# Computing the SSD decay factors from clamped gaps on ScalarE, with the handoff to VectorE and the stored cumulative-decay column

A Trainium2 kernel in raw Bass, reviewed for correctness before it was run.

## The reference

~~~python
import math
import jax, jax.numpy as jnp
from jax import lax
import numpy as np
D_MODEL = 1024
BATCH = 1
SEQ = 256
DEPTH = 2
DEC_BATCH = 8
DEC_SEQ = 4
PAST_LEN = 2048
PAGE_SIZE = 128
N_EVEN = (DEPTH + 1) // 2
N_ODD = DEPTH // 2
CHUNK = 128
EPS = 1e-6
A_HEADS = 4
A_DK = 128
A_DV = 256
A_WIDTH = A_HEADS * A_DV
B_HEADS = 16
B_HEADDIM = 64
B_WIDTH = B_HEADS * B_HEADDIM
B_GROUPS = 2
B_STATE = 128
B_CONV = 4
B_CONV_DIM = B_WIDTH + 2 * B_GROUPS * B_STATE
C_HEADS = 8
C_DK = 128
C_DV = 256
C_WIDTH = C_HEADS * C_DV
ROPE_BASE = 10000.0
D_FF = 2816
FFN_CONV = 3
A_IN = 2 * A_HEADS * A_DK + A_WIDTH + 2 * A_HEADS + A_WIDTH
B_IN = B_WIDTH + B_CONV_DIM + B_HEADS
EVEN_IN = A_IN + B_IN
EVEN_MIX = A_WIDTH + B_WIDTH
ODD_IN = 2 * C_HEADS * C_DK + 2 * C_WIDTH
kernel_name = 'mlstm_ssd_retention_convffn_hybrid_step'
def rmsnorm(x, g):
    xf = x.astype(jnp.float32)
    y = xf * lax.rsqrt(jnp.mean(xf * xf, axis=-1, keepdims=True) + EPS)
    return (y * g.astype(jnp.float32)).astype(x.dtype)
def head_norm(h, g):
    mu = jnp.mean(h, axis=-1, keepdims=True)
    hc = h - mu
    y = hc * lax.rsqrt(jnp.mean(hc * hc, axis=-1, keepdims=True) + EPS)
    return y.reshape(h.shape[0], h.shape[1], -1) * g.astype(jnp.float32)
def causal_dwconv(x, buf, w, b):
    width = w.shape[0]
    T = x.shape[1]
    xx = jnp.concatenate([buf.astype(x.dtype), x], axis=1)
    y = b + xx[:, 0:T] * w[0]
    for j in range(1, width):
        y = y + xx[:, j:j + T] * w[j]
    return y, xx[:, T:]
def rope(x, pos):
    half = x.shape[-1] // 2
    inv = ROPE_BASE ** (-jnp.arange(half, dtype=jnp.float32) / half)
    ang = pos.astype(jnp.float32)[:, None] * inv[None, :]
    cos = jnp.cos(ang)[None, :, None, :]
    sin = jnp.sin(ang)[None, :, None, :]
    x = x.astype(jnp.float32)
    x1, x2 = x[..., :half], x[..., half:]
    return jnp.concatenate([x1 * cos - x2 * sin, x1 * sin + x2 * cos], axis=-1)
def _chunks(a, L):
    b, t = a.shape[0], a.shape[1]
    return jnp.swapaxes(a.reshape((b, t // L, L) + a.shape[2:]), 0, 1)
def _unchunks(a):
    a = jnp.swapaxes(a, 0, 1)
    return a.reshape((a.shape[0], a.shape[1] * a.shape[2]) + a.shape[3:])
def mlstm_chunked(q, k, v, i_pre, f_pre, C0, n0, m0):
    f32 = jnp.float32
    T = q.shape[1]
    L = math.gcd(T, CHUNK)
    q = q.astype(f32)
    k = k.astype(f32) * (A_DK ** -0.5)
    v = v.astype(f32)
    log_i = i_pre.astype(f32)
    log_f = jax.nn.log_sigmoid(f_pre.astype(f32))
    causal = jnp.tril(jnp.ones((L, L), dtype=bool))
    def step(carry, inp):
        C, n, m = carry
        qc, kc, vc, li, lf = inp
        b = jnp.swapaxes(jnp.cumsum(lf, axis=1), 1, 2)
        li = jnp.swapaxes(li, 1, 2)
        logw = jnp.where(causal, b[..., :, None] - b[..., None, :] + li[..., None, :], -jnp.inf)
        log_prev = b + m[..., None]
        m_t = jnp.maximum(log_prev, jnp.max(logw, axis=-1))
        w_in = jnp.exp(logw - m_t[..., None])
        w_prev = jnp.exp(log_prev - m_t)
        s = jnp.einsum('blhd,bshd->bhls', qc, kc) * w_in
        num = jnp.einsum('bhls,bshv->bhlv', s, vc) + jnp.einsum('blhd,bhdv->bhlv', qc, C) * w_prev[..., None]
        den = jnp.sum(s, axis=-1) + jnp.einsum('blhd,bhd->bhl', qc, n) * w_prev
        h = num / jnp.maximum(jnp.abs(den), jnp.exp(-m_t))[..., None]
        b_last = b[..., -1]
        log_g = b_last[..., None] - b + li
        m_new = jnp.maximum(b_last + m, jnp.max(log_g, axis=-1))
        g = jnp.swapaxes(jnp.exp(log_g - m_new[..., None]), 1, 2)[..., None]
        decay = jnp.exp(b_last + m - m_new)
        C_new = C * decay[..., None, None] + jnp.einsum('bshd,bshv->bhdv', kc * g, vc)
        n_new = n * decay[..., None] + jnp.sum(kc * g, axis=1)
        return (C_new, n_new, m_new), jnp.swapaxes(h, 1, 2)
    xs = (_chunks(q, L), _chunks(k, L), _chunks(v, L), _chunks(log_i, L), _chunks(log_f, L))
    (C, n, m), h = lax.scan(step, (C0.astype(f32), n0.astype(f32), m0.astype(f32)), xs)
    return _unchunks(h), C, n, m
def ssd_chunked(x, Bm, Cm, dt, A, h0):
    f32 = jnp.float32
    bsz, T = x.shape[0], x.shape[1]
    L = math.gcd(T, CHUNK)
    E = B_HEADS // B_GROUPS
    x = x.astype(f32).reshape(bsz, T, B_GROUPS, E, B_HEADDIM)
    dt = dt.astype(f32).reshape(bsz, T, B_GROUPS, E)
    a = dt * A.astype(f32).reshape(B_GROUPS, E)
    Bm = Bm.astype(f32)
    Cm = Cm.astype(f32)
    causal = jnp.tril(jnp.ones((L, L), dtype=bool))
    def step(S, inp):
        xc, bc, cc, dtc, ac = inp
        acum = jnp.cumsum(ac, axis=1)
        at = jnp.moveaxis(acum, 1, -1)
        seg = at[..., :, None] - at[..., None, :]
        decay = jnp.where(causal, jnp.exp(jnp.where(causal, seg, 0.0)), 0.0)
        cb = jnp.einsum('blgn,bsgn->bgls', cc, bc)
        M = cb[:, :, None] * decay * jnp.moveaxis(dtc, 1, -1)[..., None, :]
        y = jnp.einsum('bgels,bsgep->blgep', M, xc)
        y = y + jnp.einsum('blgn,bgepn->blgep', cc, S) * jnp.exp(acum)[..., None]
        a_last = acum[:, -1]
        w = jnp.exp(a_last[:, None] - acum) * dtc
        S_new = S * jnp.exp(a_last)[..., None, None] + jnp.einsum('bsgep,bsgn->bgepn', xc * w[..., None], bc)
        return S_new, y
    S0 = h0.astype(f32).reshape(bsz, B_GROUPS, E, B_HEADDIM, B_STATE)
    xs = (_chunks(x, L), _chunks(Bm, L), _chunks(Cm, L), _chunks(dt, L), _chunks(a, L))
    S, y = lax.scan(step, S0, xs)
    return _unchunks(y).reshape(bsz, T, B_HEADS, B_HEADDIM), S.reshape(bsz, B_HEADS, B_HEADDIM, B_STATE)
def retention_chunked(q, k, v, S0):
    f32 = jnp.float32
    T = q.shape[1]
    L = math.gcd(T, CHUNK)
    k = k * (C_DK ** -0.5)
    v = v.astype(f32)
    log_gamma = jnp.log1p(-jnp.exp2(-5.0 - jnp.arange(C_HEADS, dtype=f32)))
    idx = jnp.arange(L, dtype=f32)
    diff = idx[:, None] - idx[None, :]
    intra = jnp.where(diff >= 0, jnp.exp(log_gamma[:, None, None] * jnp.maximum(diff, 0.0)), 0.0)
    cross = jnp.exp(log_gamma[:, None] * (idx + 1.0)).T[:, :, None]
    into = jnp.exp(log_gamma[:, None] * (L - 1.0 - idx)).T[:, :, None]
    chunk_decay = jnp.exp(log_gamma * L)
    def step(S, inp):
        qc, kc, vc = inp
        s = jnp.einsum('blhd,bshd->bhls', qc, kc) * intra
        o = jnp.einsum('bhls,bshv->blhv', s, vc) + jnp.einsum('blhd,bhdv->blhv', qc, S) * cross
        S_new = S * chunk_decay[:, None, None] + jnp.einsum('bshd,bshv->bhdv', kc * into, vc)
        return S_new, o
    S, o = lax.scan(step, S0.astype(f32), (_chunks(q, L), _chunks(k, L), _chunks(v, L)))
    return _unchunks(o), S
def even_mixer(h, C0, n0, m0, conv0, ssm0, w_in, ig_b, fg_b, a_norm_g, conv_w, conv_b,
               dt_bias, A_log, D_skip, b_norm_g, w_out):
    f32 = jnp.float32
    bsz, T, _ = h.shape
    p = h @ w_in
    sizes = [A_HEADS * A_DK, A_HEADS * A_DK, A_WIDTH, A_HEADS, A_HEADS, A_WIDTH, B_WIDTH, B_CONV_DIM, B_HEADS]
    q, k, v, ig, fg, og, z, xbc, dt = jnp.split(p, np.cumsum(sizes)[:-1].tolist(), axis=-1)
    ha, C, n, m = mlstm_chunked(q.reshape(bsz, T, A_HEADS, A_DK), k.reshape(bsz, T, A_HEADS, A_DK),
                                v.reshape(bsz, T, A_HEADS, A_DV), ig + ig_b, fg + fg_b, C0, n0, m0)
    ya = head_norm(ha, a_norm_g) * jax.nn.sigmoid(og.astype(f32))
    xbc, conv_new = causal_dwconv(xbc, conv0, conv_w, conv_b)
    xbc = jax.nn.silu(xbc.astype(f32))
    xs, Bm, Cm = jnp.split(xbc, [B_WIDTH, B_WIDTH + B_GROUPS * B_STATE], axis=-1)
    xs = xs.reshape(bsz, T, B_HEADS, B_HEADDIM)
    dt = jax.nn.softplus(dt.astype(f32) + dt_bias)
    A = -jnp.exp(A_log.astype(f32))
    yb, ssm = ssd_chunked(xs, Bm.reshape(bsz, T, B_GROUPS, B_STATE), Cm.reshape(bsz, T, B_GROUPS, B_STATE), dt, A, ssm0)
    yb = (yb + D_skip.astype(f32)[:, None] * xs).reshape(bsz, T, B_WIDTH) * jax.nn.silu(z.astype(f32))
    yg = yb.reshape(bsz, T, B_GROUPS, -1)
    yg = yg * lax.rsqrt(jnp.mean(yg * yg, axis=-1, keepdims=True) + EPS)
    yb = yg.reshape(bsz, T, B_WIDTH) * b_norm_g.astype(f32)
    out = jnp.concatenate([ya, yb], axis=-1).astype(h.dtype) @ w_out
    return out, C, n, m, conv_new, ssm
def odd_mixer(h, pos, S0, w_in, norm_g, w_out):
    f32 = jnp.float32
    bsz, T, _ = h.shape
    p = h @ w_in
    q, k, v, g = jnp.split(p, [C_HEADS * C_DK, 2 * C_HEADS * C_DK, 2 * C_HEADS * C_DK + C_WIDTH], axis=-1)
    q = rope(q.reshape(bsz, T, C_HEADS, C_DK), pos)
    k = rope(k.reshape(bsz, T, C_HEADS, C_DK), pos)
    o, S = retention_chunked(q, k, v.reshape(bsz, T, C_HEADS, C_DV), S0)
    y = head_norm(o, norm_g) * jax.nn.silu(g.astype(f32))
    return y.astype(h.dtype) @ w_out, S
def conv_ffn(h, buf, w_up, conv_w, conv_b, w_down):
    u = h @ w_up
    u, buf_new = causal_dwconv(u, buf, conv_w, conv_b)
    gate, val = jnp.split(u, 2, axis=-1)
    return (jax.nn.silu(gate) * val) @ w_down, buf_new
def trunk(x, pos, st_C, st_n, st_m, st_conv, st_h, st_S, st_f,
          norm_mix_g, norm_ffn_g, norm_final_g,
          even_w_in, mlstm_igate_b, mlstm_fgate_b, mlstm_norm_g, ssd_conv_w, ssd_conv_b,
          ssd_dt_bias, ssd_A_log, ssd_D, ssd_norm_g, even_w_out,
          odd_w_in, ret_norm_g, odd_w_out,
          ffn_w_up, ffn_conv_w, ffn_conv_b, ffn_w_down):
    nC, nn_, nm, nconv, nh, nS, nf = [], [], [], [], [], [], []
    for layer in range(DEPTH):
        j = layer // 2
        h = rmsnorm(x, norm_mix_g[layer])
        if layer % 2 == 0:
            mix, C, n, m, cv, hs = even_mixer(h, st_C[j], st_n[j], st_m[j], st_conv[j], st_h[j],
                                              even_w_in[j], mlstm_igate_b[j], mlstm_fgate_b[j], mlstm_norm_g[j],
                                              ssd_conv_w[j], ssd_conv_b[j], ssd_dt_bias[j], ssd_A_log[j],
                                              ssd_D[j], ssd_norm_g[j], even_w_out[j])
            nC.append(C); nn_.append(n); nm.append(m); nconv.append(cv); nh.append(hs)
        else:
            mix, S = odd_mixer(h, pos, st_S[j], odd_w_in[j], ret_norm_g[j], odd_w_out[j])
            nS.append(S)
        x = x + mix.astype(x.dtype)
        f, fb = conv_ffn(rmsnorm(x, norm_ffn_g[layer]), st_f[layer], ffn_w_up[layer],
                         ffn_conv_w[layer], ffn_conv_b[layer], ffn_w_down[layer])
        nf.append(fb)
        x = x + f.astype(x.dtype)
    y = rmsnorm(x, norm_final_g)
    new_state = (jnp.stack(nC).astype(st_C.dtype), jnp.stack(nn_).astype(st_n.dtype),
                 jnp.stack(nm).astype(st_m.dtype), jnp.stack(nconv).astype(st_conv.dtype),
                 jnp.stack(nh).astype(st_h.dtype), jnp.stack(nS).astype(st_S.dtype),
                 jnp.stack(nf).astype(st_f.dtype))
    return y, new_state
def _fresh(s, bsz):
    return jnp.zeros((s.shape[0], bsz) + s.shape[2:], s.dtype)
def setup_inputs(seed: int = 0) -> dict:
    key = jax.random.key(seed)
    ks = iter(jax.random.split(key, 48))
    f32 = jnp.float32
    def nrm(shape, scale):
        return jax.random.normal(next(ks), shape, f32) * scale
    def gain(shape):
        return 1.0 + nrm(shape, 0.02)
    x_prompt = nrm((BATCH, SEQ, D_MODEL), 1.0)
    x_sample = nrm((DEC_BATCH, DEC_SEQ, D_MODEL), 1.0)
    state_mlstm_C = nrm((N_EVEN, DEC_BATCH, A_HEADS, A_DK, A_DV), 0.05)
    state_mlstm_n = nrm((N_EVEN, DEC_BATCH, A_HEADS, A_DK), 0.05)
    state_mlstm_m = nrm((N_EVEN, DEC_BATCH, A_HEADS), 0.5)
    state_ssd_conv = nrm((N_EVEN, DEC_BATCH, B_CONV - 1, B_CONV_DIM), 1.0)
    state_ssd_h = nrm((N_EVEN, DEC_BATCH, B_HEADS, B_HEADDIM, B_STATE), 0.1)
    state_ret_S = nrm((N_ODD, DEC_BATCH, C_HEADS, C_DK, C_DV), 0.1)
    state_ffn_conv = nrm((DEPTH, DEC_BATCH, FFN_CONV - 1, 2 * D_FF), 1.0)
    norm_mix_g = gain((DEPTH, D_MODEL))
    norm_ffn_g = gain((DEPTH, D_MODEL))
    norm_final_g = gain((D_MODEL,))
    even_w_in = nrm((N_EVEN, D_MODEL, EVEN_IN), D_MODEL ** -0.5)
    mlstm_igate_b = nrm((N_EVEN, A_HEADS), 0.1)
    mlstm_fgate_b = jnp.linspace(3.0, 6.0, A_HEADS, dtype=f32)[None, :] + nrm((N_EVEN, A_HEADS), 0.1)
    mlstm_norm_g = gain((N_EVEN, A_WIDTH))
    ssd_conv_w = nrm((N_EVEN, B_CONV, B_CONV_DIM), B_CONV ** -0.5)
    ssd_conv_b = nrm((N_EVEN, B_CONV_DIM), 0.02)
    dt0 = jnp.exp(jax.random.uniform(next(ks), (N_EVEN, B_HEADS), f32, math.log(1e-3), math.log(1e-1)))
    ssd_dt_bias = dt0 + jnp.log(-jnp.expm1(-dt0))
    ssd_A_log = jnp.log(jax.random.uniform(next(ks), (N_EVEN, B_HEADS), f32, 1.0, 16.0))
    ssd_D = gain((N_EVEN, B_HEADS))
    ssd_norm_g = gain((N_EVEN, B_WIDTH))
    even_w_out = nrm((N_EVEN, EVEN_MIX, D_MODEL), EVEN_MIX ** -0.5)
    odd_w_in = nrm((N_ODD, D_MODEL, ODD_IN), D_MODEL ** -0.5)
    ret_norm_g = gain((N_ODD, C_WIDTH))
    odd_w_out = nrm((N_ODD, C_WIDTH, D_MODEL), C_WIDTH ** -0.5)
    ffn_w_up = nrm((DEPTH, D_MODEL, 2 * D_FF), D_MODEL ** -0.5)
    ffn_conv_w = nrm((DEPTH, FFN_CONV, 2 * D_FF), FFN_CONV ** -0.5)
    ffn_conv_b = nrm((DEPTH, 2 * D_FF), 0.02)
    ffn_w_down = nrm((DEPTH, D_FF, D_MODEL), D_FF ** -0.5)
    return {'x_prompt': x_prompt, 'x_sample': x_sample,
            'state_mlstm_C': state_mlstm_C, 'state_mlstm_n': state_mlstm_n, 'state_mlstm_m': state_mlstm_m,
            'state_ssd_conv': state_ssd_conv, 'state_ssd_h': state_ssd_h, 'state_ret_S': state_ret_S,
            'state_ffn_conv': state_ffn_conv,
            'norm_mix_g': norm_mix_g, 'norm_ffn_g': norm_ffn_g, 'norm_final_g': norm_final_g,
            'even_w_in': even_w_in, 'mlstm_igate_b': mlstm_igate_b, 'mlstm_fgate_b': mlstm_fgate_b,
            'mlstm_norm_g': mlstm_norm_g, 'ssd_conv_w': ssd_conv_w, 'ssd_conv_b': ssd_conv_b,
            'ssd_dt_bias': ssd_dt_bias, 'ssd_A_log': ssd_A_log, 'ssd_D': ssd_D, 'ssd_norm_g': ssd_norm_g,
            'even_w_out': even_w_out,
            'odd_w_in': odd_w_in, 'ret_norm_g': ret_norm_g, 'odd_w_out': odd_w_out,
            'ffn_w_up': ffn_w_up, 'ffn_conv_w': ffn_conv_w, 'ffn_conv_b': ffn_conv_b, 'ffn_w_down': ffn_w_down}
def reference(x_prompt, x_sample, state_mlstm_C, state_mlstm_n, state_mlstm_m, state_ssd_conv, state_ssd_h,
              state_ret_S, state_ffn_conv, norm_mix_g, norm_ffn_g, norm_final_g,
              even_w_in, mlstm_igate_b, mlstm_fgate_b, mlstm_norm_g, ssd_conv_w, ssd_conv_b,
              ssd_dt_bias, ssd_A_log, ssd_D, ssd_norm_g, even_w_out,
              odd_w_in, ret_norm_g, odd_w_out,
              ffn_w_up, ffn_conv_w, ffn_conv_b, ffn_w_down):
    weights = (norm_mix_g, norm_ffn_g, norm_final_g,
               even_w_in, mlstm_igate_b, mlstm_fgate_b, mlstm_norm_g, ssd_conv_w, ssd_conv_b,
               ssd_dt_bias, ssd_A_log, ssd_D, ssd_norm_g, even_w_out,
               odd_w_in, ret_norm_g, odd_w_out,
               ffn_w_up, ffn_conv_w, ffn_conv_b, ffn_w_down)
    bsz = x_prompt.shape[0]
    pos_prompt = jnp.arange(x_prompt.shape[1], dtype=jnp.int32)
    pos_sample = PAST_LEN + jnp.arange(x_sample.shape[1], dtype=jnp.int32)
    y_prompt, (p_C, p_n, p_m, p_conv, p_h, p_S, p_f) = trunk(
        x_prompt, pos_prompt,
        _fresh(state_mlstm_C, bsz), _fresh(state_mlstm_n, bsz), _fresh(state_mlstm_m, bsz),
        _fresh(state_ssd_conv, bsz), _fresh(state_ssd_h, bsz), _fresh(state_ret_S, bsz),
        _fresh(state_ffn_conv, bsz), *weights)
    y_sample, (s_C, s_n, s_m, s_conv, s_h, s_S, s_f) = trunk(
        x_sample, pos_sample, state_mlstm_C, state_mlstm_n, state_mlstm_m, state_ssd_conv, state_ssd_h,
        state_ret_S, state_ffn_conv, *weights)
    return (y_prompt, y_sample, p_C, p_n, p_m, p_conv, p_h, p_S, p_f, s_C, s_n, s_m, s_conv, s_h, s_S, s_f)
_drawn_inputs = setup_inputs
def setup_inputs(seed=0):
    import zlib
    import numpy as np
    out = dict(_drawn_inputs(seed))
    spreads = {}
    factors = {'norm_final_g': 2.818,
     'mlstm_norm_g': 6.515,
     'ssd_D': 5.523,
     'ssd_norm_g': 3.252,
     'ret_norm_g': 6.859,
     'ffn_conv_b': 2.97}
    for name, (base, spread) in spreads.items():
        noise = np.random.default_rng([zlib.crc32(name.encode()), seed]).standard_normal(out[name].shape)
        drawn = base * np.exp(spread * noise) if base else spread * noise
        out[name] = __import__('jax').numpy.asarray(drawn.astype(out[name].dtype))
    for name, factor in factors.items():
        out[name] = (out[name] * factor).astype(out[name].dtype)
    return out
~~~

## The kernel before

This version produced NaN or inf:

~~~text
NonfiniteError: dt.float32@bank7_set:[[512, 128], [1, 256]]_acted has 58 nonfinite elements, 0.177001953125%
~~~

Parts that the change does not touch are left out, as marked.

~~~python
import math
from contextlib import ExitStack
import numpy as np
import concourse.bass as bass
from concourse import mybir
F32 = mybir.dt.float32
F32R = mybir.dt.float32r
ALU = mybir.AluOpType
ACT = mybir.ActivationFunctionType
P = 128
D = 1024
KD = D // P
TP, NB, TS = 256, 8, 4
NS = NB * TS
T = TP + NS
EPS = 1e-6
AH, AV = 4, 256
CH, CV = 8, 256
BH, BP, BG = 16, 64, 2
HG = BH // BG
GW = HG * BP
KSCALE = P ** -0.5
FF = 2816
KF = FF // P
XB = 12
W1, W2 = 3, 2
CHUNK = 8
RING = 4
PAIRS, SI0 = BH // 2, 3
LATE = ((0, 1, 2), (3, 4, 5), (6, 7))
TOGETHER = {"a": 1, "r": 2}
DECAY_DVE = (1, 4)
WARM = 8
SLOTS = 5
SSLOTS = 11
BLK = 2 * P + P + NS
HUGE = 3e38
MASKED = ((slice(0, P), slice(0, TP + P)), (slice(0, NS), slice(TP + P, BLK)))
LOG_GAMMA = [math.log1p(-2.0 ** (-5.0 - h)) for h in range(CH)]
XORDER = (8, 9, 10, 11, 0, 1, 2, 3, 4, 5, 6, 7)
EVEN = [("q", i) for i in range(AH)] + [("gates", 0)] + [("k", i) for i in range(AH)]
for _n in range(4):
    EVEN += [("v", 2 * _n), ("v", 2 * _n + 1), ("xbc", _n)]
for _h in range(AH):
    EVEN += [("xbc", 4 + 2 * _h), ("xbc", 5 + 2 * _h), ("og", 2 * _h), ("og", 2 * _h + 1)]
EVEN += [("z", i) for i in range(8)]
BODY, FILL = 21, 37
ODD = [("rq", i) for i in range(CH)] + [("rk", i) for i in range(CH)] + [("rv", 0), ("rv", 1), ("rg", 0)]
for _h in range(CH - 1):
    ODD += [("rv", 2 * _h + 2), ("rv", 2 * _h + 3), ("rg", 2 * _h + 1), ("rg", 2 * _h + 2)]
ODD += [("rg", 15)]
LEAD = 2 * CH + 3
UP = [("up", i) for i in range(2 * KF)]
OUT = [("out", i) for i in range(KD)]
PHASES = [("even", EVEN, KD), ("even_out", OUT, 16), ("up0", UP, KD), ("down0", OUT, KF),
          ("odd", ODD, KD), ("odd_out", OUT, 16), ("up1", UP, KD), ("down1", OUT, KF)]
def plan_tiles():
    tiles, start, at = [], {}, 0
    for phase, kinds, k in PHASES:
        start[phase] = len(tiles)
        for n, (kind, i) in enumerate(kinds):
# ... lines 62 to 68 left out
TILES, START, CHUNKS = plan_tiles()
# ... lines 70 to 76 left out
def parts():
    t = 0
    while t < len(TILES):
        K = TILES[t][3]
# ... lines 81 to 88 left out
JOBS, BEFORE, BANK, CLAIMS = [], {}, {}, []
RINGS = {"mix": (4, 5, 6, 7), "five": (3, 4, 5, 6, 7)}
def plan_banks():
# ... lines 92 to 167 left out
    turned_back("a", AH - 1, "five")
    for i in range(PAIRS):
        for h in (2 * i + 2, 2 * i + 3):
            if h < BH:
# ... lines 172 to 199 left out
    O = START["odd"]
# ... lines 201 to 237 left out
EARLY_STATES, LATE_STATES = (1, 3), (5, 7)
VALUE = [START["even"] + n for n, (kind, _) in enumerate(EVEN) if kind == "v"]
GATES = START["even"] + EVEN.index(("gates", 0))
# ... lines 241 to 248 left out
JOB = {name: n for n, (name, _) in enumerate(JOBS)}
JOB_EMPTIED = [1 + sum(by == JOBS[n][1] for _, by in JOBS[:n]) for n in range(len(JOBS))]
CONSTS = {}
# ... lines 252 to 256 left out
CONST_W = _at
VECS = {}
# ... lines 259 to 264 left out
VEC_W = _at
CHUNK_READ = {}
# ... lines 267 to 274 left out
E_OUT, R_IN, R_OUT = (place(START[_p], 0)[0] for _p in ("even_out", "odd", "odd_out"))
def build(nc, xin, wts, consts, starts, vecs, sconv, fconv, c_in, r_in, h_in,
          y_out, c_out, cp_out, m_out, sconv_out, h_out, hp_out, r_out, rp_out, f_out):
    ctx = ExitStack()
    with ctx:
        words = nc.sbuf_bytes_remaining // 4 - 32
        at0 = nc.sbuf_base
        ctx.enter_context(nc.sbuf_tensor("arena", [P, words], F32))
# ... lines 283 to 317 left out
        HH = ffn.take("HH", [P, KF, T], F32R)
        HL = ffn.take("HL", [P, KF, T], F32R)
        att = Area(conv.at)
        E = att.take("E", [P, 2, BLK])
        Sp = att.take("Sp", [P, 2, BLK])
        qTm = att.take("qTm", [P, 2, NB, NS])
        kg = att.take("kg", [P, 2, 2, P])
# ... lines 325 to 356 left out
        zT = even.take("zT", [P, 8, T])
        cols = even.take("cols", [P, 3, 2 * P])
        adec = even.take("adec", [P, AH, NB])
        sdec = even.take("sdec", [P, NB, BH])
        rowS = even.take("rowS", [P, BLK], F32R)
        cbm0 = even.take("cbm0", [P, BLK])
        identR = even.take("identR", [P, P], F32R)
        foldR = even.take("foldR", [P, NS], F32R)
        drop = nc.alloc_sbuf_tensor_at("drop", [P, BLK], F32R, offset=at_cst + 4 * CONSTS["drop"][0])
        rsm = even.take("rsm", [P, 6, 16])
        rw = Area(conv.at)
        slab = rw.take("slab", [P, 2, T])
        rows = rw.take("rows", [P, 9, T])
        nM = rw.take("nM", [P, T])
        ac = rw.take("ac", [P, T])
        dg = rw.take("dg", [P, NB, BH])
        resets = rw.take("resets", [P, 2, T])
# ... lines 374 to 387 left out
        at_cbm1 = (sd.at + 31) // 32 * 32
        assert at_cbm1 + 4 * BLK <= att.at
        cbm = [cbm0[:], nc.alloc_sbuf_tensor_at("cbm1", [P, BLK], F32, offset=at_cbm1)[:]]
        pst = nc.alloc_sbuf_tensor_at("pst", [P, 2, GW], F32, offset=at_sst)
        sd = Area(at_sst)
        rst2 = nc.alloc_sbuf_tensor_at("rst2", [P, BG, T], F32, offset=at_sst + 4 * 2 * GW)
        E2 = sd.take("E2", [P, 4, BLK])
        assert sd.at <= at_fout
        odd = Area(att.at)
# ... lines 397 to 417 left out
        banks = [ctx.enter_context(nc.psum_tensor(f"bank{i}", [P, 512], F32)) for i in range(8)]
        def mb(name):
            return banks[BANK[name]]
        def sem(name):
            return ctx.enter_context(nc.semaphore(name))
        resets_in, kgm_ready, cm_ready = sem("resets_in"), sem("kgm_ready"), sem("cm_ready")
        x_in = [sem(f"x_in{i}") for i in range(2)]
        const_in, table_in, vec_in = sem("const_in"), sem("table_in"), sem("vec_in")
        sst_in, fst_in = sem("sst_in"), sem("fst_in")
        raw_in = [sem(f"raw_in{i}") for i in range(RING)]
        st_in = [sem(f"st_in{i}") for i in range(SLOTS)]
        st_out = [sem(f"st_out{i}") for i in range(SLOTS)]
        sts_in = [sem(f"sts_in{i}") for i in range(SSLOTS)]
        sts_out = [sem(f"sts_out{i}") for i in range(SSLOTS)]
        pout_out = [sem(f"pout_out{i}") for i in range(2)]
        pst_out, fout_out, small_out, y_stored = (sem(n) for n in ("pst_out", "fout_out", "small_out", "y_stored"))
        act_step, dve_step, pool_step = sem("act_step"), sem("dve_step"), sem("pool_step")
        hi_ready, lo_ready, mid_read = sem("hi_ready"), sem("lo_ready"), sem("mid_read")
        gemm_done, mix_done = sem("gemm_done"), sem("mix_done")
        gemm_dve, ssq_ready, tap_done = sem("gemm_dve"), sem("ssq_ready"), sem("tap_done")
        mix_act, mix_dve = sem("mix_act"), sem("mix_dve")
        blank = sem("blank")
        x_ready, sq_ready, rstd_ready = sem("x_ready"), sem("sq_ready"), sem("rstd_ready")
        xhi_ready, xlo_ready = sem("xhi_ready"), sem("xlo_ready")
        zeroed, fill_done, tail_done, conv_done = (sem(n) for n in ("zeroed", "fill_done", "tail_done", "conv_done"))
        silu_done, hid_ready, hidhi_ready, hidlo_ready = (sem(n) for n in ("silu_done", "hid_ready", "hidhi_ready", "hidlo_ready"))
        row_dve, row_act, slab_ready = sem("row_dve"), sem("row_act"), sem("slab_ready")
        exp_ready, drop_ready, qm_ready = sem("exp_ready"), sem("drop_ready"), sem("qm_ready")
        var_ready, inv_ready, yn_ready = sem("var_ready"), sem("inv_ready"), sem("yn_ready")
        yhi_ready, ylo_ready = sem("yhi_ready"), sem("ylo_ready")
        xws_ready, e_ready, xw_ready = sem("xws_ready"), sem("e_ready"), sem("xw_ready")
        dec_ready, bm_ready = sem("dec_ready"), sem("bm_ready")
        zq_ready, sq2_ready, srs_ready, yg_ready = (sem(n) for n in ("zq_ready", "sq2_ready", "srs_ready", "yg_ready"))
        rope_ready, y_ready, si_ready = sem("rope_ready"), sem("y_ready"), sem("si_ready")
        ROW = [slice(i * NS, (i + 1) * NS) for i in range(3)]
        QUAD = [slice(i * NS, (i + 1) * NS) for i in range(4)]
        STACK = slice(0, 3 * NS)
        zs_ready = sem("zs_ready")
        rows_hi, parts_ready = sem("rows_hi"), sem("parts_ready")
        PARTS = {"ac": slice(0, 2 * NS), "nM": slice(2 * NS, 4 * NS)}
        SPLITS = ((nM, AH, 2 * NS), (ac, BH, 0))
        PIECES = ((slice(0, TP), slice(0, TP)), (slice(TP, BLK), slice(P, T)))
        kst_hi, klo_ready = sem("kst_hi"), sem("klo_ready")
        vst_hi, vst_ready = sem("vst_hi"), sem("vst_ready")
        xt_ready, xst_hi, bst_hi = sem("xt_ready"), sem("xst_hi"), sem("bst_hi")
        class Steps:
            def __init__(self, eng, own_sem):
                self.eng, self.own, self.count, self.last = eng, own_sem, {}, None
            def do(self, ins, s=None):
                s = self.own if s is None else s
                self.count[s.name] = self.count.get(s.name, 0) + 1
                ins.then_inc(s, 1)
                self.last = (s, self.count[s.name])
# ... lines 471 to 478 left out
        def wait_empty(eng, name):
            n = JOB[name]
            eng.wait_ge(mix_act if JOBS[n][1] == "act" else mix_dve, JOB_EMPTIED[n])
        def wait_read(eng, c):
            kind, n = CHUNK_READ[c]
# ... lines 484 to 492 left out
        H = ((hH, hL), (upH, upL), (hH, hL), (hH, hL))
# ... lines 494 to 504 left out
        COLS = T0 + 15
        FRONT = T0 + BODY - 1
        XBC = [T0 + EVEN.index(("xbc", i)) for i in range(XB)]
        OG = [T0 + EVEN.index(("og", i)) for i in range(8)]
        RV = [START["odd"] + ODD.index(("rv", i)) for i in range(16)]
        HEADS = [("a", h, h) for h in range(AH)] + [("r", h, AH + h) for h in range(CH)]
# ... lines 511 to 632 left out
        def _(pe):
            mm = nc.tensor.matmul
            def tiles(ts, rhs, operand=None, k0=0, k1=None):
                K = TILES[ts[0]][3]
# ... lines 637 to 693 left out
            def scores(out, k, q):
                mm(out[:, 0:TP], k[:, 0:P], q[:, 0:TP], start=True, stop=True)
                mm(out[:, TP:TP + P], k[:, P:TP], q[:, P:TP], start=True, stop=True)
                return mm(out[0:NS, TP + P:BLK], k[:, TP:T], q[:, TP:T], start=True, stop=True)
            def log_rows(name, part, h, masked):
                out = free_bank(name)
                one = foldR[part, h:h + 1].broadcast_to([2 * NS, P])
                if masked:
                    mm(out[:, 0:BLK], identR[:], drop[:], start=True, stop=False)
                mm(out[:, 0:BLK], one, rowS[part], start=not masked, stop=True).then_inc(mix_done, 1)
            def row_max(h):
                log_rows(f"abc{h}", PARTS["nM"], h, True)
# ... lines 706 to 813 left out
            def cb(g):
                out = free_bank(f"cb{g}")
                scores(out, xbcT[:, 8 + g, :], xbcT[:, 10 + g, :]).then_inc(mix_done, 1)
            def sbc(h):
                log_rows(f"sbc{h}", PARTS["ac"], h, False)
            def filler(i):
# ... lines 820 to 969 left out
            O = START["odd"]
# ... lines 971 to 1003 left out
        def _(eng):
# ... lines 1005 to 1038 left out
            def norm(n):
# ... lines 1040 to 1044 left out
                s.do(act(rstd[:], rstd[:], ACT.Exp, scale=-0.5), rstd_ready)
            def first_tap(n, t, x, width, tap, bias):
                wait_tile_empty(eng, t)
                eng.wait_ge(fill_done, n + 1)
# ... lines 1049 to 1081 left out
            def inverse(hg):
                eng.wait_ge(var_ready, hg + 1)
                s.do(act(sm[:, 5, :], sm[:, 4, :], ACT.Ln, bias=eps))
                s.settle()
                s.do(act(sm[:, 6, :], sm[:, 5, :], ACT.Exp, scale=-0.5), inv_ready)
            def product(name, dst, scale=1.0):
                wait_job(eng, name)
                s.do(act(dst, mb(name)[:, 0:dst.shape[-1]], ACT.Copy, scale=scale), mix_act)
            def ffn(l):
                t0 = START[f"up{l}"]
# ... lines 1092 to 1116 left out
            def gate_exponentials():
                log_and_exp()
                eng.wait_ge(row_dve, 2)
                for x, n, at in SPLITS:
                    for to, of in PIECES:
                        s.do(act(rowS[at:at + n, to], x[at:at + n, of], ACT.Copy), rows_hi)
                s.do(act(slab[64:64 + AH, 0, :], rows[0:AH, 3, :], ACT.Exp, scale=-1.0))
                s.do(act(slab[32:32 + AH, 0, TP:T], rows[0:AH, 4, TP:T], ACT.Exp))
                s.do(act(rows[0:AH, 5, :], rows[0:AH, 5, :], ACT.Exp))
                s.do(act(rsm[0:AH, 2, 0:NB], rsm[0:AH, 2, 0:NB], ACT.Exp))
                s.do(act(slab[96:96 + BH, 1, :], rows[0:BH, 2, :], ACT.Exp, scale=-1.0))
                s.do(act(slab[64:64 + BH, 1, :], ac[0:BH, :], ACT.Exp))
                s.do(act(rsm[0:BH, 3, 0:NB], smp(ac[0:BH, :])[:, :, TS - 1], ACT.Exp), row_act)
            def silu_x(n):
                i = XORDER[n]
# ... lines 1132 to 1139 left out
            for i in range(KD):
                if i % (KD // 2) == 0:
                    eng.wait_ge(x_in[i // (KD // 2)], 16)
                s.do(act(hH[:, i, :], xT[:, i, :], ACT.Copy, scale=v("norm0", i)), xhi_ready)
                if i % (KD // 2) == 1:
                    split(i // (KD // 2))
# ... lines 1146 to 1151 left out
            eng.wait_ge(table_in, 16)
            s.do(act(rowS[:], const("drop"), ACT.Copy, scale=0.0))
            s.do(act(drop[:], const("drop"), ACT.Copy))
            s.do(act(foldR[:], fold, ACT.Copy))
            s.do(act(identR[:], ident, ACT.Copy), drop_ready)
            def finish(t):
                kind, i = TILES[t][1:3]
                if kind == "gates":
                    log_and_exp()
                    eng.wait_ge(row_dve, 1)
                    s.do(act(rows[0:AH, 3, :], rows[0:AH, 3, :], ACT.Exp))
                    s.do(act(rows[0:BH, 4, :], rows[0:BH, 4, :], ACT.Exp))
                    s.do(act(rsm[0:BH, 5, 0:1], v("alog", p=BH), ACT.Exp))
                    s.settle()
                    s.do(act(rows[0:AH, 3, :], rows[0:AH, 3, :], ACT.Ln, bias=1.0))
                    s.do(act(rows[0:BH, 4, :], rows[0:BH, 4, :], ACT.Ln, bias=1.0), row_act)
                elif kind == "xbc":
                    if i >= 4:
# ... lines 1170 to 1181 left out
            eng.wait_ge(zeroed, 3)
            s.do(act(vst[STACK, AV + 1:AV + 2], ones[STACK, 0:1], ACT.Copy, scale=0.0))
            def step_a(t):
                split(last_chunk(t) + 3)
# ... lines 1186 to 1192 left out
            for h in range(AH):
                t = T0 + BODY + 4 * h
                step_a(t)
                gates_and_inputs((2 * h - 2, 2 * h - 1) if h else (), (2 * h + 1, 2 * h + 2, 2 * h + 3) if h == 1 else (2 * h + 2, 2 * h + 3) if h else (0, 1, 2))
                step_a(t + 1)
                if h + 2 < AH:
                    weights("a", h + 2, h + 2)
                product(f"aoi{h}", num[:, h % 2, 2, 0:AV + 1], cols[:, 2, 32 + h:33 + h])
                product(f"ao0{h}", num[:, h % 2, 0, 0:AV + 1])
                step_a(t + 2)
                if h > 1:
                    back("a", h - 2, y_even)
                product(f"ao1{h}", num[:, h % 2, 1, 0:AV + 1])
                if h:
                    inverse(h - 1)
                if h >= 2:
                    eng.wait_ge(pout_out[h % 2], 16 * (h // 2))
                product(f"asp{h}", pout[:, h % 2, 0:AV + 1])
                if h:
                    wait_job(eng, f"ass{h - 1}.{NB - 1}")
                for row in ROW[0:2]:
                    s.do(act(vst[row, 0:AV + 1], values_a(h, 2)[0:NS], ACT.Copy), vst_hi)
                step_a(t + 3)
                if h + 1 < AH:
                    keys("a", h + 1, h + 1)
            def decays(h):
                wait_job(eng, f"sbc{h}")
                if h >= 4:
                    wait_job(eng, f"sy{(h - 4) // 2}")
                b, x = mb(f"sbc{h}"), E2[:, h % 4, :]
                c = P + h
                s.do(act(x[:, 0:TP], b[:, 0:TP], ACT.Exp, bias=cols[:, 0, c:c + 1]))
                s.do(act(x[:, TP:TP + P], b[:, TP:TP + P], ACT.Exp, bias=cols[:, 1, c:c + 1]))
                s.do(act(x[0:NS, TP + P:BLK], b[0:NS, TP + P:BLK], ACT.Exp, bias=cols[0:NS, 2, c:c + 1]), mix_act)
            t = T0 + FILL
            step_a(t)
            gates_and_inputs((2 * AH - 2, 2 * AH - 1), (XB - 2, XB - 1))
            eng.wait_ge(tail_done, XB)
            split(last_chunk(t + 1) + 3)
            for g in range(BG):
                wait_job(eng, f"bn{g}")
                b = mb(f"bn{g}")
                s.do(act(bnat[:, 0:2, g, :], b[:, 0:TP].rearrange("p (g n) -> p g n", g=2), ACT.Copy))
                s.do(act(bst[ROW[0], g, :], b[0:NS, TP:TP + P], ACT.Copy), bst_hi)
                s.do(act(bst[ROW[2], g, :], b[0:NS, TP:TP + P], ACT.Copy), bst_hi)
                s.do(act(bnat[0:NS, 2, g, :], b[0:NS, TP:TP + P], ACT.Copy), mix_act)
            back("a", AH - 2, y_even)
            for i in (3, 4):
                eng.wait_ge(st_out[i], 16)
            decays(0)
            decays(1)
            inverse(AH - 1)
            for i in range(PAIRS):
                split(place(t + 2 + i, 0)[0] + 3)
                for h in (2 * i + 2, 2 * i + 3):
                    if h < BH:
                        decays(h)
                if i == 0:
                    back("a", AH - 1, y_even)
                if i == 4:
                    eng.wait_ge(xt_ready, 1)
                    for row in ROW[0:2]:
                        s.do(act(xws[row, :], xt[0:NS, :], ACT.Copy), xst_hi)
            split(E_OUT + 2 + 3)
            for i in range(8):
                wait_tile_empty(eng, T0 + FILL + i)
                s.do(act(zT[:, i, :], zT[:, i, :], ACT.Silu), zs_ready)
            log_and_exp()
            def group_scale(g):
                for i in range(4 * g, 4 * g + 4):
                    eng.wait_ge(zq_ready, i + 1)
                    s.do(act(xbcT[:, i, :], zT[:, i, :], ACT.Square), sq2_ready)
                wait_job(eng, f"sn{g}")
                s.do(act(rst2[:, g, :], mb(f"sn{g}")[:, 0:T], ACT.Ln, scale=1.0 / GW, bias=eps), mix_act)
                s.settle()
                s.do(act(rst2[:, g, :], rst2[:, g, :], ACT.Exp, scale=-0.5), srs_ready)
            def group_high(g):
                for i in range(4 * g, 4 * g + 4):
                    eng.wait_ge(yg_ready, i + 1)
                    y_high(8 + i, y_even(8 + i)[0], zT[:, i, :])
            group_scale(0)
            group_high(0)
            for g in range(BG):
                wait_job(eng, f"sp{g}")
                s.do(act(pst[:, g, :], mb(f"sp{g}")[:, :], ACT.Copy), mix_act)
            split(E_OUT + 3 + 3)
            group_scale(1)
# ... lines 1280 to 1282 left out
            O = START["odd"]
# ... lines 1284 to 1335 left out
        def _(eng):
            s = Steps(eng, dve_step)
            do, settle = s.do, s.settle
            ts, tt, stt = nc.vector.tensor_scalar, nc.vector.tensor_tensor, nc.vector.scalar_tensor_tensor
            copy = nc.vector.tensor_copy
            at = [0]
            def split(upto):
                while at[0] <= min(upto, CHUNKS - 1):
                    c = at[0]
                    eng.wait_ge(hi_ready, c + 1)
# ... lines 1346 to 1349 left out
            def low(n, i):
                eng.wait_ge(xhi_ready, KD * n + i + 1)
                hi, lo = H[n]
                do(stt(out=lo[:, i, :], in0=xT[:, i, :], scalar=v(f"norm{n}", i), in1=hi[:, i, :].bitcast(F32),
                       op0=ALU.mult, op1=ALU.subtract), xlo_ready)
            def out_tiles(phase, n):
# ... lines 1356 to 1376 left out
            def turned(name, dst):
                wait_job(eng, name)
                b = mb(name)
                do(copy(dst(slice(0, 2), P), b[:, 0:TP].rearrange("p (g n) -> p g n", g=2)))
                do(copy(dst(2, NS), b[0:NS, TP:TP + P]), mix_dve)
            def column(s_, i, g):
                n = NS if g == 2 else P
                return cols[0:n, g, P * s_ + i:P * s_ + i + 1]
            def front(kind, h, hg):
                sl = hg % 2
# ... lines 1387 to 1391 left out
                b = mb(f"{kind}sc{h}")
                do(stt(out=Sp[:, sl, 0:TP + P], in0=b[:, 0:TP + P], scalar=KSCALE, in1=E[:, sl, 0:TP + P],
                       op0=ALU.mult, op1=ALU.mult))
                do(stt(out=Sp[0:NS, sl, TP + P:BLK], in0=b[0:NS, TP + P:BLK], scalar=KSCALE,
                       in1=E[0:NS, sl, TP + P:BLK], op0=ALU.mult, op1=ALU.mult), mix_dve)
            def statistics(kind, h, hg):
                sl = hg % 2
# ... lines 1399 to 1402 left out
                if kind == "a":
                    den = num[:, sl, :, AV]
                    do(stt(out=sm[:, 0, :], in0=den, scalar=-1.0, in1=den, op0=ALU.mult, op1=ALU.max))
                settle()
                for g in range(3):
                    do(nc.vector.bn_aggr(out=mv[:, g, :], in_=stats[:, g, :]))
                if kind == "a":
                    do(tt(sm[:, 1, :], sm[:, 0, :], cols[:, :, 64 + h], ALU.max))
                    settle()
                    do(nc.vector.reciprocal(sm[:, 2, :], sm[:, 1, :]))
# ... lines 1413 to 1416 left out
                else:
                    settle()
                    do(copy(sm[:, 4, :], mv[:, :, 1]), var_ready)
            def normalise(kind, h, hg):
                sl = hg % 2
# ... lines 1422 to 1424 left out
                else:
                    do(copy(sm[:, 7, :], sm[:, 6, :]))
                settle()
                for g in range(3):
                    do(ts(num[:, sl, g, 0:CV], num[:, sl, g, 0:CV], mv[:, g, 0:1], sm[:, 7, g:g + 1],
                          ALU.subtract, ALU.mult), yn_ready if g == 2 else None)
            def back(kind, h):
                for i in range(2):
# ... lines 1433 to 1438 left out
                    else:
                        gate, gain = (gT[:, n, :] if n < 8 else hF[:, n - 8, :]), v("rg", n)
                    do(stt(out=yF[:, n % 2, :], in0=mb(f"{kind}yt{n}")[:, 0:T], scalar=gain, in1=gate,
                           op0=ALU.mult, op1=ALU.mult), mix_dve)
            def convolve(n, x, width, taps):
                eng.wait_ge(tap_done, n + 1)
                y = cy[:, n % 4, 0:width]
                for j in range(1, len(taps)):
                    if j > 1:
                        settle()
                    do(stt(out=y, in0=x[:, j:j + width], scalar=taps[j], in1=y, op0=ALU.mult, op1=ALU.add),
                       conv_done if j == len(taps) - 1 else None)
            def ffn(l):
# ... lines 1452 to 1464 left out
                out_tiles(f"down{l}", 2 * l + 2)
            a4, b16 = slice(0, AH), slice(0, BH)
            li, fx, dx, f3, d4, lf, dt = (rows[a4, 0, :], rows[a4, 1, :], rows[b16, 2, :], rows[a4, 3, :],
                                          rows[b16, 4, :], rows[a4, 5, :], rows[b16, 6, :])
            a, cum, M, ends = slab[a4, 0, :], rows[a4, 8, :], rows[a4, 1, :], rsm[a4, 0, 0:NB + 1]
            def gate_inputs(t):
                b = mb(t)
                wait_tile(eng, t)
                do(tt(li, b[0:AH, 0:T], rstd[a4], ALU.mult))
                do(tt(fx, b[32:32 + AH, 0:T], rstd[a4], ALU.mult))
                do(tt(dx, b[64:64 + BH, 0:T], rstd[b16], ALU.mult), gemm_dve)
                settle()
                do(ts(li, li, v("igb", p=AH), None, ALU.add))
                do(ts(fx, fx, v("fgb", p=AH), None, ALU.add))
                do(ts(dx, dx, v("dtb", p=BH), None, ALU.add))
                settle()
                do(stt(out=f3, in0=fx, scalar=-1.0, in1=fx, op0=ALU.mult, op1=ALU.min))
                do(stt(out=d4, in0=dx, scalar=-1.0, in1=dx, op0=ALU.mult, op1=ALU.min), row_dve)
            def gate_sums():
                eng.wait_ge(row_act, 1)
                do(stt(out=lf, in0=fx, scalar=0.0, in1=f3, op0=ALU.min, op1=ALU.subtract))
                do(stt(out=dt, in0=dx, scalar=0.0, in1=d4, op0=ALU.max, op1=ALU.add))
                settle()
                do(copy(slab[32:32 + BH, 1, :], dt))
                do(ts(rows[b16, 7, :], dt, rsm[b16, 5, 0:1], -1.0, ALU.mult, ALU.mult))
                settle()
                kp, dp = resets[:, 0, :], resets[:, 1, :]
                eng.wait_ge(resets_in, 16)
                scan = nc.vector.tensor_tensor_scan
                do(scan(out=cum, data0=kp[a4], data1=lf, initial=0.0, op0=ALU.mult, op1=ALU.add))
                do(scan(out=ac[b16, :], data0=kp[b16], data1=rows[b16, 7, :], initial=0.0, op0=ALU.mult, op1=ALU.add))
                settle()
                do(ts(slab[b16, 1, :], ac[b16, :], -1.0, None, ALU.mult))
                do(tt(a, li, cum, ALU.subtract))
                settle()
                do(copy(li, a))
                settle()
                first = smp(li)[:, :, 0]
                do(tt(first, first, m0, ALU.max))
                settle()
                do(scan(out=M, data0=dp[a4], data1=li, initial=0.0, op0=ALU.add, op1=ALU.max))
                settle()
            def gate_logs():
                do(copy(ends[:, 0:1], M[:, TP - 1:TP]))
                do(copy(ends[:, 1:NB + 1], smp(M)[:, :, TS - 1]))
                do(ts(nM[2 * NS:2 * NS + AH, :], M, -1.0, None, ALU.mult))
                do(tt(rows[a4, 3, :], cum, M, ALU.add))
                settle()
                do(copy(rsm[a4, 1, 0:1], rows[a4, 3, TP - 1:TP]))
                do(copy(rsm[a4, 1, 1:NB + 1], smp(rows[a4, 3, :])[:, :, TS - 1]))
                do(tt(smp(rows[a4, 4, :]), bc(m0, 2, TS), smp(M), ALU.subtract))
                do(ts(rows[a4, 5, 0:TP], a[:, 0:TP], ends[:, 0:1], None, ALU.subtract))
                do(tt(smp(rows[a4, 5, :]), smp(a), bc(ends[:, 1:NB + 1], 2, TS), ALU.subtract))
                do(tt(rsm[a4, 2, 0:NB], m0, ends[:, 1:NB + 1], ALU.subtract))
                do(ts(rows[b16, 2, 0:TP], ac[b16, 0:TP], ac[b16, TP - 1:TP], None, ALU.subtract))
                do(tt(smp(rows[b16, 2, :]), smp(ac[b16, :]), bc(smp(ac[b16, :])[:, :, TS - 1], 2, TS), ALU.subtract), row_dve)
            def gate_slab():
                eng.wait_ge(row_act, 2)
                do(ts(slab[96:96 + AH, 0, :], rows[a4, 5, :], KSCALE, None, ALU.mult))
                do(tt(dg[b16], bc(rsm[b16, 3, 0:NB], 2, BH), bc(ident[b16, 0:BH], 1, NB), ALU.mult), slab_ready)
            def gate_columns():
                for c in range(2):
# ... lines 1527 to 1529 left out
                    for quad in QUAD[1:]:
                        do(copy(cols[quad, 2, at:at + wide], mb(f"col{c}")[0:NS, TP + at % P:TP + at % P + wide]))
                    turned(f"col{c}", lambda g, p: cols[0:p, g, c * P:(c + 1) * P])
                wait_job(eng, "adec")
                do(copy(adec[:], mb("adec")[:, 0:AH * NB].rearrange("p (h b) -> p h b", h=AH)), mix_dve)
                wait_job(eng, "sdec")
                do(copy(sdec[:], mb("sdec")[:, 0:NB * BH].rearrange("p (b h) -> p b h", b=NB)), mix_dve)
                settle()
            def convolve_x(m):
# ... lines 1539 to 1575 left out
            def updates_a(h, bs):
                for b_ in bs:
                    wait_job(eng, f"ass{h}.{b_}")
                    x = state(2 * h + b_ // 4)[:, b_ % 4, 0:AV + 1]
                    do(stt(out=x, in0=x, scalar=adec[:, h, b_:b_ + 1], in1=mb(f"ass{h}.{b_}")[:, 0:AV + 1],
                           op0=ALU.mult, op1=ALU.add), mix_dve)
            split(last_chunk(T0) + 3)
# ... lines 1583 to 1621 left out
            def masked_scores(g):
                wait_job(eng, f"cb{g}")
                b = mb(f"cb{g}")
                for part in MASKED:
                    do(stt(out=cbm[g][part], in0=drop[part].bitcast(F32), scalar=-1.0, in1=b[part],
                           op0=ALU.is_ge, op1=ALU.mult), mix_dve if part[0].stop == NS else None)
                settle()
            masked_scores(0)
            def xn(i):
                wait_job(eng, f"xn{i}")
                b = mb(f"xn{i}")
                dtc = cols[:, :, P + 32 + 2 * i:P + 32 + 2 * i + 2]
                do(tt(xdt[:, 0:2, i * P:(i + 1) * P].rearrange("p g (h e) -> p g h e", h=2),
                      b[:, 0:TP].rearrange("p (g h e) -> p g h e", g=2, h=2), bc(dtc[:, 0:2, :], 3, BP), ALU.mult))
# ... lines 1636 to 1640 left out
            def si(g):
# ... lines 1642 to 1645 left out
                do(tt(r3(itmp[:, :]), r3(mb(f"si{g}")[:, :]),
                      bc(cols[:, 2, P + 64 + g * HG:P + 64 + (g + 1) * HG], 2, BP), ALU.mult), mix_dve)
                settle()
                eng.sem_inc(si_ready, 1)
            def sx(g):
                wait_job(eng, f"sx{g}")
                settle()
                y = xbcT[:, 4 * g:4 * g + 4, TP:T]
                do(tt(y, mb(f"sx{g}")[:, 0:4 * NS].rearrange("p (i t) -> p i t", i=4), y, ALU.add), mix_dve)
            def su(g, b_):
                x = sts[(g * NB + b_) % SSLOTS]
                if g and b_ in DECAY_DVE:
                    x3 = x.rearrange("p (h e) -> p h e", h=HG)
                    do(tt(x3, x3, bc(sdec[:, b_, g * HG:(g + 1) * HG], 2, BP), ALU.mult))
                wait_job(eng, f"su{g}.{b_}")
                if g and b_ in DECAY_DVE:
                    settle()
                else:
                    eng.wait_ge(dec_ready, g * NB + b_ + 1 - g * sum(d < b_ for d in DECAY_DVE))
                do(tt(x, mb(f"su{g}.{b_}")[:, :], x, ALU.add), mix_dve)
            for i in range(PAIRS + 1):
                if i < PAIRS:
                    t = T0 + FILL + 2 + i
                    if t <= START["even_out"]:
                        evacuate(t - 1)
                    split(place(t, 0)[0] + 3)
                for h in (2 * i, 2 * i + 1):
                    if h < BH:
                        wait_empty(eng, f"sbc{h}")
                        x, c = E2[:, h % 4, :], cbm[h // HG]
                        for part in MASKED:
                            do(stt(out=x[part], in0=x[part], scalar=HUGE, in1=c[part], op0=ALU.min, op1=ALU.mult),
                               e_ready if part[0].stop == NS else None)
                if i:
                    m = i - 1
                    wait_job(eng, f"sy{m}")
                    do(stt(out=xbcT[:, m, :], in0=xbcT[:, m, :], scalar=v("D", m), in1=mb(f"sy{m}")[:, 0:T],
                           op0=ALU.mult, op1=ALU.add), mix_dve)
                if i + 3 < PAIRS:
                    xn(i + 3)
                if i == 0:
                    eng.wait_ge(st_out[2], 32)
                    masked_scores(1)
                if i == SI0 + 1:
                    settle()
                    eng.wait_ge(small_out, 32)
                    do(tt(xt[0:NS, :].rearrange("p (h e) -> p h e", h=BH), xdt[0:NS, 2, :].rearrange("p (h e) -> p h e", h=BH),
                          bc(cols[0:NS, 2, P + 96:P + 96 + BH], 2, BP), ALU.mult), xt_ready)
                    si(0)
                if i == SI0 + 2:
                    sx(0)
                if i > PAIRS - 3:
                    for b_ in LATE[i - PAIRS + 2]:
                        su(0, b_)
            split(E_OUT + 2 + 3)
            for g in range(2):
                x = xdt[:, g, :].rearrange("p (h e) -> p h e", h=BH)
                do(tt(x, x, bc(cols[:, g, P + 96:P + 96 + BH], 2, BP), ALU.mult), xw_ready if g else None)
            def gated(g):
                for i in range(4 * g, 4 * g + 4):
                    eng.wait_ge(zs_ready, i + 1)
                    do(tt(zT[:, i, :], zT[:, i, :], xbcT[:, i, :], ALU.mult), zq_ready)
            def group_norm(g):
                eng.wait_ge(srs_ready, g + 1)
                for i in range(4 * g, 4 * g + 5):
                    if i < 4 * g + 4:
                        do(stt(out=zT[:, i, :], in0=zT[:, i, :], scalar=v("sg", i), in1=rst2[:, g, :],
                               op0=ALU.mult, op1=ALU.mult), yg_ready)
                    if i > 4 * g:
# ... lines 1715 to 1732 left out
            O = START["odd"]
# ... lines 1734 to 1767 left out
            def updates(h, ends):
                for b_ in ends:
                    wait_job(eng, f"rss{h}.{b_}")
                    x = state(2 * (AH + h) + b_ // 4)[:, b_ % 4 - 1:b_ % 4 + 1, 0:CV]
                    do(stt(out=x, in0=x, scalar=math.exp(LOG_GAMMA[h] * TS),
                           in1=mb(f"rss{h}.{b_}")[:, 0:2 * CV].rearrange("p (m w) -> p m w", m=2),
                           op0=ALU.mult, op1=ALU.add), mix_dve)
# ... lines 1775 to 2014 left out
def constants():
# ... lines 2016 to 2031 left out
    put("mine", np.tile(ns, 3)[:, None] // TS == np.arange(NB)[None, :])
# ... lines 2033 to 2055 left out
def kernel(**inputs):
# ... lines 2057 to 2120 left out
    args = [nc.dram_tensor(k, x.shape, F32, kind="ExternalInput").ap() for k, x in ins.items()]
    args += [nc.dram_tensor(k, s, F32, kind="ExternalOutput").ap() for k, s in outs.items()]
# ... lines 2123 to 2143 left out
~~~

## The change

The decay factor between a key and a query is the exponential of a difference of cumulative log-decays. That difference is non-positive for causal pairs and may be large and positive for pairs the mask removes. The new code stores the cumulative sum itself as the per-key column and has ScalarE form `Relu(col - row)` straight from PSUM for a pair of heads. It then takes `Exp` of the negated gap in place in SBUF, so no factor exceeds one. VectorE multiplies by the masked scores with a plain `tensor_tensor` once `decay_ready` reports the head.

~~~diff
--- before.py
+++ after.py
@@ -33,9 +33,8 @@
 WARM = 8
 SLOTS = 5
 SSLOTS = 11
 BLK = 2 * P + P + NS
-HUGE = 3e38
 MASKED = ((slice(0, P), slice(0, TP + P)), (slice(0, NS), slice(TP + P, BLK)))
 LOG_GAMMA = [math.log1p(-2.0 ** (-5.0 - h)) for h in range(CH)]
 XORDER = (8, 9, 10, 11, 0, 1, 2, 3, 4, 5, 6, 7)
 EVEN = [("q", i) for i in range(AH)] + [("gates", 0)] + [("k", i) for i in range(AH)]
@@ -442,8 +441,9 @@
         zeroed, fill_done, tail_done, conv_done = (sem(n) for n in ("zeroed", "fill_done", "tail_done", "conv_done"))
         silu_done, hid_ready, hidhi_ready, hidlo_ready = (sem(n) for n in ("silu_done", "hid_ready", "hidhi_ready", "hidlo_ready"))
         row_dve, row_act, slab_ready = sem("row_dve"), sem("row_act"), sem("slab_ready")
         exp_ready, drop_ready, qm_ready = sem("exp_ready"), sem("drop_ready"), sem("qm_ready")
+        decay_ready = sem("decay_ready")
         var_ready, inv_ready, yn_ready = sem("var_ready"), sem("inv_ready"), sem("yn_ready")
         yhi_ready, ylo_ready = sem("yhi_ready"), sem("ylo_ready")
         xws_ready, e_ready, xw_ready = sem("xws_ready"), sem("e_ready"), sem("xw_ready")
         dec_ready, bm_ready = sem("dec_ready"), sem("bm_ready")
@@ -1214,17 +1214,24 @@
                     s.do(act(vst[row, 0:AV + 1], values_a(h, 2)[0:NS], ACT.Copy), vst_hi)
                 step_a(t + 3)
                 if h + 1 < AH:
                     keys("a", h + 1, h + 1)
-            def decays(h):
+            def gaps(h):
                 wait_job(eng, f"sbc{h}")
                 if h >= 4:
                     wait_job(eng, f"sy{(h - 4) // 2}")
                 b, x = mb(f"sbc{h}"), E2[:, h % 4, :]
-                c = P + h
-                s.do(act(x[:, 0:TP], b[:, 0:TP], ACT.Exp, bias=cols[:, 0, c:c + 1]))
-                s.do(act(x[:, TP:TP + P], b[:, TP:TP + P], ACT.Exp, bias=cols[:, 1, c:c + 1]))
-                s.do(act(x[0:NS, TP + P:BLK], b[0:NS, TP + P:BLK], ACT.Exp, bias=cols[0:NS, 2, c:c + 1]), mix_act)
+                for g, n, a, z in ((0, P, 0, TP), (1, P, TP, TP + P), (2, NS, TP + P, BLK)):
+                    s.do(act(x[0:n, a:z], b[0:n, a:z], ACT.Relu, scale=-1.0, bias=cols[0:n, g, P + h:P + h + 1]),
+                         mix_act if g == 2 else None)
+            def decays(i):
+                for h in (2 * i, 2 * i + 1):
+                    gaps(h)
+                s.settle()
+                for h in (2 * i, 2 * i + 1):
+                    for part in MASKED:
+                        s.do(act(E2[:, h % 4, :][part], E2[:, h % 4, :][part], ACT.Exp, scale=-1.0),
+                             decay_ready if part[0].stop == NS else None)
             t = T0 + FILL
             step_a(t)
             gates_and_inputs((2 * AH - 2, 2 * AH - 1), (XB - 2, XB - 1))
             eng.wait_ge(tail_done, XB)
@@ -1239,15 +1246,13 @@
             back("a", AH - 2, y_even)
             for i in (3, 4):
                 eng.wait_ge(st_out[i], 16)
             decays(0)
-            decays(1)
             inverse(AH - 1)
             for i in range(PAIRS):
                 split(place(t + 2 + i, 0)[0] + 3)
-                for h in (2 * i + 2, 2 * i + 3):
-                    if h < BH:
-                        decays(h)
+                if i + 1 < PAIRS:
+                    decays(i + 1)
                 if i == 0:
                     back("a", AH - 1, y_even)
                 if i == 4:
                     eng.wait_ge(xt_ready, 1)
@@ -1493,9 +1498,9 @@
                 scan = nc.vector.tensor_tensor_scan
                 do(scan(out=cum, data0=kp[a4], data1=lf, initial=0.0, op0=ALU.mult, op1=ALU.add))
                 do(scan(out=ac[b16, :], data0=kp[b16], data1=rows[b16, 7, :], initial=0.0, op0=ALU.mult, op1=ALU.add))
                 settle()
-                do(ts(slab[b16, 1, :], ac[b16, :], -1.0, None, ALU.mult))
+                do(copy(slab[b16, 1, :], ac[b16, :]))
                 do(tt(a, li, cum, ALU.subtract))
                 settle()
                 do(copy(li, a))
                 settle()
@@ -1670,12 +1675,12 @@
                         evacuate(t - 1)
                     split(place(t, 0)[0] + 3)
                 for h in (2 * i, 2 * i + 1):
                     if h < BH:
-                        wait_empty(eng, f"sbc{h}")
+                        eng.wait_ge(decay_ready, h + 1)
                         x, c = E2[:, h % 4, :], cbm[h // HG]
                         for part in MASKED:
-                            do(stt(out=x[part], in0=x[part], scalar=HUGE, in1=c[part], op0=ALU.min, op1=ALU.mult),
+                            do(tt(x[part], x[part], c[part], ALU.mult),
                                e_ready if part[0].stop == NS else None)
                 if i:
                     m = i - 1
                     wait_job(eng, f"sy{m}")
~~~

## The check

The check is the build for the chip, then a run in the instruction-level simulator with its race detector on. The run must end, and the outputs must be finite and agree with the reference within bounds. The ways it can end:

A. it passes
B. a data race: two accesses to the same memory (SBUF, PSUM or DRAM) that nothing orders, a PSUM bank conflict among them
C. a semaphore race: a wait that different increments can meet, or an increment or clear that is not ordered with a wait and can change what the wait sees
D. deadlock or hang: instructions wait on each other for ever, whether the build finds the cycle, the simulator stops, or the run times out
E. NaN or inf turns up in an output or on the way
F. wrong values: finite, but they differ from the reference by more than the check allows
G. a read of memory that was never written or still holds another tile's data, or an access out of bounds
H. the build refuses the kernel: no space, an operand or instruction that the hardware rules do not allow, or a check of the builder such as low-precision accumulation
I. the chip stops the program with an error

## The review, before the run

**Numerics.** `ac` is a running sum of non-positive terms with resets. For a causal pair `ac[s] - ac[t]` is therefore at least 0.

- The old `Exp(b + col)` used `-ac[s]`. A masked pair with a gap above about 88 overflowed, and `min` with `HUGE` came only after that overflow.
- The new form gives `Relu(-b + ac[s])`, then `Exp(-gap)`. Causal pairs get `exp(ac[t] - ac[s])`. Future pairs and pairs from another sample sequence get a finite value of at most 1.
- `masked_scores` has already put 0 in `cbm` for dropped pairs, so their product is 0. Very large gaps underflow to 0. Nothing here can become infinite.

**Sign change in the slab.** `do(copy(slab[b16, 1, :], ac[b16, :]))` feeds `cols[:, g, P + h]`.

- The other shown readers of that plane use offsets `P + 32` (dt), `P + 64` (`exp(ac)`) and `P + 96` (weight into the state). The row side, `rowS`, is filled from `ac` itself, so it does not depend on the sign.
- Only `gaps` is seen to read `P + h`, and it passes `scale=-1.0` to match. A reader hidden in an omitted line would give wrong values.

**Banks.** `gaps` reads `sbc{h}` in three pieces and raises `mix_act` on `g == 2`. That is one increment per head, in the order 0, 1, 2, 3 and so on as before, so `JOB_EMPTIED` still holds. The later `Exp` reads only SBUF, so the bank may be reused at that point.

**ScalarE reading its own writes.** `s.settle()` stands between the two `gaps` calls and the `Exp` loop.

- Its last recorded step is the `mix_act` increment of the second head. The earlier pieces precede it on the same in-order engine.
- `group_scale` already settles on `mix_act`, and `gate_inputs` already settles on a final increment that covers earlier `dve_step` writes.

**`E2` slots.** Head h uses slot `h % 4`.

- For `h >= 4`, `gaps` waits for `sy{(h - 4) // 2}`. That matmul follows the VectorE product in the same slot, so both old users are finished. Heads 4 and 5 wait for `sy0`, which read heads 0 and 1.
- The first writes still follow the `st_out[3]` and `st_out[4]` waits.

**`decay_ready`.** Only ScalarE raises it, once per head, on the part whose stop is `NS`. After head h the value is h + 1, and VectorE waits for `h + 1`. The total is 16 for 16 heads. The increment follows both `Exp` pieces in order.

**Progress.** `decays(0)` covers heads 0 and 1, and `decays(i + 1)` covers 2i + 2 and 2i + 3, up to head 15.

- The first `Exp` of a pair now needs both `sbc` jobs. Between its waits for those two heads, VectorE did only the first head's mask product, so no bank release is newly held back.
- The matmul `sy` of a pair needs both heads in any case. `decays(1)` has no `sy` wait, and `decays(2)` needs `sy0`, which needs only `decays(0)` and VectorE trip 0. No cycle appears.

**Shapes and uninitialised reads.**

- `MASKED` covers `[0:128, 0:384]` and `[0:32, 384:416]`. The three `gaps` pieces write 0:256, 256:384 and 384:416 over the same partitions, so every element is written before `Exp`.
- The two inputs of the new `tt` both start at partition 0 and are fp32.
- Per the Trainium skill page "ScalarE: Activation LUTs", Relu sits in every table set as filler, and scale and a per-partition bias are ordinary operands.
- The visible semaphore allocations number a little over a hundred, so one more fits in the 256 on the core, of which some are reserved.

**Least trusted place.** The earlier run stopped on non-finite data, so what follows it in execution is not shown to be sound. The `cbm1` overlay is the main case: `masked_scores(1)` waits for `st_out[2]` at 32, and heads 8 to 15 use the result. Its address depends on omitted layout lines. The visible assertion `at_cbm1 + 4 * BLK <= att.at` and that store wait look deliberate, and this change does not touch them.

Chances: A 0.77, B 0.06, C 0.02, D 0.04, E 0.03, F 0.05, G 0.01, H 0.02, I 0.00.

Forecast: A

## The result

The version passed the check. It also gave the right result on a Trainium2 chip.

## Why

**The overflow.** The failing version applied `ACT.Exp` straight to `b[:, 0:TP]` with the column as bias. The reported tensor is 128 partitions by 256 columns, the shape of that piece, and 58 of 32768 elements is the stated 0.177 percent. An overflow confined to a corner of the masked triangle would give a count that small. Which job held bank 7 cannot be read from the printed lines, so the match is strong but indirect.

`HUGE` came too late. VectorE took the `min` after ScalarE had already produced the infinity. A product of 3e38 and a zero from `cbm` would have been 0, but the check refuses non-finite data on the way.

**The new numbers.** `ACT.Relu` with `scale=-1.0` and the bias `cols[0:n, g, P + h:P + h + 1]` gives `max(ac[s] - ac[t], 0)`. `Exp` with `scale=-1.0` then stays between 0 and 1.

- A causal gap is non-negative up to rounding, so the clamp leaves it alone. Masked pairs are clamped to a factor of 1 or decay, and `cbm` turns them into 0.
- This needs the column sign to change with the formula: `do(copy(slab[b16, 1, :], ac[b16, :]))`. With the old `-1.0` kept, the gap would be `-(ac[t] + ac[s])`, finite and wrong (not run).

**The handoff.** `mix_act` now rises when PSUM has been read, before any `Exp` of that pair. The old consumer line `wait_empty(eng, f"sbc{h}")` would therefore have let VectorE multiply gaps, or race with the `Exp` (not run).

- The change replaces it with `eng.wait_ge(decay_ready, h + 1)`. ScalarE raises `decay_ready` once per head, on the part where `part[0].stop == NS`, which is the second and last part.
- Heads go up in order, so the value is h + 1 after head h and 16 at the end.

**The bank count.** `mix_act if g == 2 else None` keeps one increment per head, in the old head order. `JOB_EMPTIED` counts emptied jobs, so an increment on each of the three pieces would have let later waits pass early (not run).

**The in-place Exp.** `s.settle()` stands between the `Relu` writes of both heads and the `Exp` reads of the same `E2` bytes. Without it that read-after-write on ScalarE has no wait (not run).

**The four slots.** Slot `h % 4` is used again four heads later. `wait_job(eng, f"sy{(h - 4) // 2}")` in `gaps` precedes the first new write, for `h >= 4`. Heads 4 and 5 wait for `sy0`, which consumes heads 0 and 1.

**Progress.** On ScalarE, `decays(0)` comes before the loop and needs no `sy`. On VectorE, trip 0 multiplies heads 0 and 1. Of the `sy` jobs, `decays(2)`, reached in ScalarE's trip 1, needs only `sy0`. The printed lines show no cycle from working in pairs, and the run ended.

**What is not settled.** No run with one of these pieces removed is shown. The bodies of `settle` and `wait_job`, the TensorE code for `sy`, and the bank map are left out. For those, the pass itself is the evidence.

## On a chip

A simulator pass leaves open whether the chip's `Exp` and `Relu`, evaluated from tables, agree closely enough. The Trainium skill page "ScalarE: Activation LUTs" gives a measured error of up to 165 ULP for `exp` on inputs in [1, 2), while the arguments here are at most 0, and says a function missing from the active table set returns wrong values without a fault. For this version the reported chip run closed the question, for the inputs it used.

## The review in hindsight

The forecast was right. The step that decided it was seeing that the old code "overflowed, and `min` with `HUGE` came only after that overflow", while the new form stays bounded because the gap is clamped before the exponential. The second deciding step was the `decay_ready` count: one increment per head on the last part, and h + 1 awaited.

The review also separated the release of the PSUM bank (`mix_act`) from the readiness of the factor. That is the point where the old wait would have become unsafe, though it did not say so in those words.

Its least trusted place, the `cbm1` overlay, held. The concern that an earlier stop hides what runs later was reasonable, and the pass answered it. The review did not check the reported shape of 128 by 256 and the 58 elements against the first `Exp` piece, which would have tied the old failure to the changed lines more firmly.

## What to carry to other kernels

Bound an exponent before the exponential, not after it: a later `min` and a zero mask can repair the result, but the infinity has already existed and this check refuses it. When a producer gains a second pass after reading PSUM, the signal that frees the bank no longer says the data is ready, so give the consumer its own semaphore and count its increments per item. When a sign moves from a stored operand into a `scale`, find every reader of that stored operand.
